# A change to a kernel

A Trainium2 kernel in Tile. Each change is traced through the code before it is run; then its result is given, and at the end why.

## The inputs

From the reference program:

~~~python
D_MODEL = 1024
BATCH = 1
SEQ = 512
DEPTH = 1
CHUNK = 64
MIX_WIDTH = D_MODEL
CONV_W = MIX_WIDTH // 2
LRU_W = MIX_WIDTH - CONV_W
N_CONV_HEADS = 8
N_LRU_HEADS = 8
CONV_HD = CONV_W // N_CONV_HEADS
LRU_HD = LRU_W // N_LRU_HEADS
SHORT_CONV_K = 3
LRU_CONV_K = 4
LRU_C = 8.0
N_IN = 3 * CONV_W + 2 * LRU_W
PEER_HEADS = 8
PEER_TOPK = 16
N_KEYS = 128
N_EXPERTS = N_KEYS * N_KEYS
PEER_DK = 128
PEER_DK_HALF = PEER_DK // 2
PEER_BLOCK = 128
EPS = 1e-6
kernel_name = "hybrid_conv_rglru_peer_adaln_block"
_drawn_inputs = setup_inputs
def setup_inputs(seed: int = 0) -> dict:
    key = jax.random.key(seed)
    ks = jax.random.split(key, 24)
    f32 = jnp.float32
    L = DEPTH
    def nrm(k, shape, scale):
        return jax.random.normal(k, shape, f32) * scale
    a8 = jax.random.uniform(ks[13], (L, N_LRU_HEADS, LRU_HD), f32, 0.9, 0.999)
    a_base = a8 ** (1.0 / LRU_C)
    lru_lambda = jnp.log(a_base) - jnp.log1p(-a_base)
    return {
        "x": nrm(ks[0], (BATCH, SEQ, D_MODEL), 1.0),
        "c": nrm(ks[1], (BATCH, D_MODEL), 1.0),
        "w_ada": nrm(ks[2], (L, D_MODEL, 6 * D_MODEL), 0.5 * D_MODEL ** -0.5),
        "b_ada": nrm(ks[3], (L, 6 * D_MODEL), 0.02),
        "norm1_g": 1.0 + nrm(ks[4], (L, D_MODEL), 0.02),
        "w_in": nrm(ks[5], (L, D_MODEL, N_IN), D_MODEL ** -0.5),
        "conv_a_w": nrm(ks[6], (L, SHORT_CONV_K, CONV_W), SHORT_CONV_K ** -0.5),
        "conv_b_w": nrm(ks[7], (L, LRU_CONV_K, LRU_W), LRU_CONV_K ** -0.5),
        "conv_b_b": nrm(ks[8], (L, LRU_W), 0.02),
        "w_r": nrm(ks[9], (L, N_LRU_HEADS, LRU_HD, LRU_HD), LRU_HD ** -0.5),
        "b_r": nrm(ks[10], (L, N_LRU_HEADS, LRU_HD), 0.02),
        "w_i": nrm(ks[11], (L, N_LRU_HEADS, LRU_HD, LRU_HD), LRU_HD ** -0.5),
        "b_i": nrm(ks[12], (L, N_LRU_HEADS, LRU_HD), 0.02),
        "lru_lambda": lru_lambda,
        "gn_a": 1.0 + nrm(ks[14], (L, CONV_W), 0.02),
        "gn_b": 1.0 + nrm(ks[15], (L, LRU_W), 0.02),
        "w_out": nrm(ks[16], (L, MIX_WIDTH, D_MODEL), MIX_WIDTH ** -0.5),
        "norm2_g": 1.0 + nrm(ks[17], (L, D_MODEL), 0.02),
        "w_q": nrm(ks[18], (L, D_MODEL, PEER_HEADS * PEER_DK), D_MODEL ** -0.5),
        "sub_keys": nrm(ks[19], (L, PEER_HEADS, 2, N_KEYS, PEER_DK_HALF), PEER_DK_HALF ** -0.5),
        "expert_u": nrm(ks[20], (L, N_EXPERTS, D_MODEL), D_MODEL ** -0.5),
        "expert_v": nrm(ks[21], (L, N_EXPERTS, D_MODEL), PEER_HEADS ** -0.5),
        "final_g": 1.0 + nrm(ks[22], (D_MODEL,), 0.02),
    }
def setup_inputs(seed=0):
    import zlib
    import numpy as np
    out = dict(_drawn_inputs(seed))
    spreads = {}
    factors = {'norm1_g': 5.495,
     'conv_b_b': 3.281,
     'b_r': 53.912,
     'b_i': 48.931,
     'gn_a': 22.112,
     'gn_b': 53.321,
     'norm2_g': 29.417,
     'final_g': 22.299}
    for name, (base, spread) in spreads.items():
        noise = np.random.default_rng([zlib.crc32(name.encode()), seed]).standard_normal(out[name].shape)
        drawn = base * np.exp(spread * noise) if base else spread * noise
        out[name] = __import__('jax').numpy.asarray(drawn.astype(out[name].dtype))
    for name, factor in factors.items():
        out[name] = (out[name] * factor).astype(out[name].dtype)
    return out
~~~

## The kernel

This version passes the check below.

~~~python
from contextlib import ExitStack
import concourse.bass as bass
import concourse.tile as tile
from concourse import mybir
from concourse._compat import with_exitstack
F32 = mybir.dt.float32
FR = mybir.dt.float32r
F16 = mybir.dt.float16
I32 = mybir.dt.int32
U32 = mybir.dt.uint32
AF = mybir.ActivationFunctionType
OP = mybir.AluOpType
AX = mybir.AxisListType
T = 512
D = 1024
KB = 8
NT = 4
NE = 128
EPS = 1e-6
SMALL = {}
_off = 0
for _n, _w in (("c", 8), ("b_ada", 48), ("n1g", 8), ("n2g", 8), ("caw", 12), ("cbw", 16), ("cbb", 4),
               ("br", 4), ("bi", 4), ("lam", 4), ("gna", 4), ("gnb", 4)):
    SMALL[_n] = (_off, _w)
    _off += _w
NSMALL = _off
@with_exitstack
def block_kernel(ctx, tc, xT, small, w_ada, b_ada, w_in, w_r, w_i, w_out, w_q, keys, uT, u, v, final_g, out, dbg=None):
    nc = tc.nc
    dbg = dbg or {}
    PS = bass.MemoryType.PSUM
    const = ctx.enter_context(tc.tile_pool(name="const", bufs=1))
    persist = ctx.enter_context(tc.tile_pool(name="persist", bufs=1))
    wring = ctx.enter_context(tc.tile_pool(name="wring", bufs=2))
    dram = ctx.enter_context(tc.tile_pool(name="dram", bufs=1, space=bass.MemoryType.DRAM))
    def sm(name, lo=0, n=None):
        o, w = SMALL[name]
        return small_sb[:, o + lo:o + lo + (w if n is None else n)]
    small_sb = const.tile([128, NSMALL], F32, name="small_sb")
    nc.sync.dma_start(small_sb, small)
    ii = const.tile([128, 128], I32, name="ii")
    nc.gpsimd.iota(ii, pattern=[[1, 128]], base=0, channel_multiplier=-1)
    ident = const.tile([128, 128], F32, name="ident")
    nc.vector.tensor_scalar(ident, ii, 0.0, None, op0=OP.is_equal)
    iota = const.tile([128, 128], F32, name="iota")
    nc.gpsimd.iota(iota, pattern=[[1, 128]], base=0, channel_multiplier=0, allow_small_or_imprecise_dtypes=True)
    ones = const.tile([128, 1], F32, name="ones")
    nc.vector.memset(ones, 1.0)
    hind = const.tile([128, 2], F32, name="hind")
    nc.vector.memset(hind, 0.0)
    for s in range(2):
        nc.vector.memset(hind[64 * s:64 * s + 64, s:s + 1], 1.0)
    h2h = persist.tile([128, KB, T], FR, name="h2h")
    h2l = persist.tile([128, KB, T], FR, name="h2l")
    def load_w(src):
        raw = wring.tile([128, KB, 128], F32, name="wraw", bufs=3)
        nc.sync.dma_start(raw, src)
        return raw
    def split_w(raw):
        hi = wring.tile([128, KB, 128], FR, name="whi")
        lo = wring.tile([128, KB, 128], FR, name="wlo")
        nc.scalar.activation(hi, raw, AF.Copy)
        nc.vector.tensor_sub(lo, raw, hi.bitcast(F32))
        return hi, lo
    def mm3(ps, hi, lo, xh, xl, ks, first, last):
        for k in ks:
            nc.tensor.matmul(ps, hi[:, k, :], xh(k), start=first and k == ks[0], stop=False)
            nc.tensor.matmul(ps, hi[:, k, :], xl(k), start=False, stop=False)
            nc.tensor.matmul(ps, lo[:, k, :], xh(k), start=False, stop=last and k == ks[-1])
    pro = ExitStack()
    pers2 = pro.enter_context(tc.tile_pool(name="pers2", bufs=1))
    xs = pers2.tile([128, KB, T], F32, name="xs")
    nc.sync.dma_start(xs, xT.rearrange("(k p) t -> p k t", p=128))
    keys_sb = pers2.tile([128, 8, 128], F32, name="keys_sb")
    psA = pro.enter_context(tc.tile_pool(name="psA", bufs=1, space=PS))
    psZ = pro.enter_context(tc.tile_pool(name="psZ", bufs=1, space=PS))
    sq_pool = pro.enter_context(tc.tile_pool(name="sq", bufs=2))
    mx = ExitStack()
    mixp = mx.enter_context(tc.tile_pool(name="mixp", bufs=1))
    ybuf_h = mixp.tile([128, KB, T], FR, name="ybuf_h")
    ybuf_l = mixp.tile([128, KB, T], FR, name="ybuf_l")
    bd = mixp.tile([128, 2, 4, 128], F32, name="bd")
    nc.vector.memset(bd, 0.0)
    adac = const.tile([128, 48], F32, name="adac")
    tiny = const.tile([128, 4, 16], F32, name="tiny")
    def rsqrt_small(dst, src, scale, n):
        m = const.tile([128, 64], F32, name="rs_m")[:, :n]
        t = const.tile([128, 64], F32, name="rs_t")[:, :n]
        nc.vector.tensor_scalar(m, src, scale, EPS, op0=OP.mult, op1=OP.add)
        nc.scalar.activation(t, m, AF.Sqrt)
        nc.vector.reciprocal(dst, t)
        nc.vector.tensor_mul(t, dst, dst)
        nc.vector.tensor_mul(t, t, m)
        nc.vector.tensor_scalar(t, t, -0.5, 1.5, op0=OP.mult, op1=OP.add)
        nc.vector.tensor_mul(dst, dst, t)
    grow = None
    adx = ExitStack()
    ada_pool = adx.enter_context(tc.tile_pool(name="ada", bufs=3, side="right"))
    if True:
        def ada_group(g):
            pr = psA.tile([128, T], F32, name="ps_row")
            nc.vector.memset(pr, 0.0)
            for k in range(KB):
                wt = ada_pool.tile([128, 2048], F32, name="wada")
                nc.sync.dma_start(wt, w_ada[k * 128:(k + 1) * 128, g * 2048:(g + 1) * 2048])
                for b in range(4):
                    nc.tensor.matmul(pr[32 * b:32 * b + 1, :], cs[:, k:k + 1], wt[:, b * 512:(b + 1) * 512],
                                     start=(k == 0), stop=(k == KB - 1), skip_group_check=True)
            row = ada_pool.tile([128, T], F32, name="row", bufs=2)
            nc.scalar.activation(row, pr, AF.Copy)
            pc = psA.tile([128, 4, 128], F32, name="ps_row")
            for j in range(4):
                nc.tensor.transpose(pc[:, j, :], row[:, j * 128:(j + 1) * 128], ident)
            o = SMALL["b_ada"][0] + g * 16
            nc.vector.tensor_add(adac[:, g * 16:(g + 1) * 16].rearrange("p (b j) -> p b j", b=4),
                                 pc.rearrange("p j (b r) -> p b j r", r=32)[:, :, :, 0],
                                 small_sb[:, o:o + 16].rearrange("p (b j) -> p b j", b=4))
            return row
        cs = const.tile([128, KB], F32, name="cs")
        nc.scalar.activation(cs, sm("c"), AF.Silu)
        pst = psA.tile([128, NT], F32, name="ps_col")
        def stat(src, k, first, last):
            for t in range(NT):
                nc.tensor.matmul(pst[:, t:t + 1], src[:, t * 128:(t + 1) * 128], ones,
                                 start=first and t == 0, stop=last and t == NT - 1, skip_group_check=True)
        def rows_of(ps, rstd):
            for t in range(NT):
                nc.tensor.matmul(ps[:, t * 128:(t + 1) * 128], rstd[:, t:t + 1].to_broadcast([128, 128]), ident,
                                 start=True, stop=True)
        for k in range(KB):
            sq = sq_pool.tile([128, T], F32, name="sq")
            nc.scalar.activation(sq, xs[:, k, :], AF.Square)
            stat(sq, k, k == 0, k == KB - 1)
        rstd1 = const.tile([128, NT], F32, name="rstd1")
        rsqrt_small(rstd1, pst, 1.0 / D, NT)
        psr = psA.tile([128, T], F32, name="ps_rs")
        rows_of(psr, rstd1)
        ada_group(0)
        for s in range(2):
            for w, wsrc in enumerate((w_r, w_i)):
                nc.sync.dma_start(bd[64 * s:64 * s + 64, w, :, 64 * s:64 * s + 64],
                                  wsrc[s::2].rearrange("h i j -> i h j"))
        sp = const.tile([128, 4], F32, name="sp")
        l4 = const.tile([128, 8, 4], F32, name="l4")
        lam = sm("lam")
        z_, tn, e_, w_, w2, ac = (l4[:, i, :] for i in range(6))
        nc.vector.tensor_scalar(z_, lam, -1.0, None, op0=OP.mult)
        nc.vector.tensor_tensor(z_, z_, lam, op=OP.max)
        nc.scalar.activation(tn, z_, AF.Tanh, scale=1.0 / 16)
        nc.vector.tensor_scalar(e_, tn, 1.0, None, op0=OP.add)
        nc.vector.reciprocal(e_, e_)
        nc.vector.tensor_scalar(tn, tn, -1.0, 1.0, op0=OP.mult, op1=OP.add)
        nc.vector.tensor_mul(e_, e_, tn)
        for _ in range(3):
            nc.vector.tensor_mul(e_, e_, e_)
        nc.vector.tensor_scalar(w_, e_, 2.0, None, op0=OP.add)
        nc.vector.reciprocal(w_, w_)
        nc.vector.tensor_mul(w_, w_, e_)
        nc.vector.tensor_mul(w2, w_, w_)
        nc.vector.memset(ac, 1.0 / 15)
        for n in range(6, -1, -1):
            nc.vector.tensor_mul(ac, ac, w2)
            nc.vector.tensor_scalar(ac, ac, 1.0 / (2 * n + 1), None, op0=OP.add)
        nc.vector.tensor_mul(ac, ac, w_)
        nc.vector.tensor_scalar(z_, lam, -1.0, 0.0, op0=OP.mult, op1=OP.max)
        nc.vector.tensor_scalar(ac, ac, 8.0, None, op0=OP.mult)
        nc.vector.scalar_tensor_tensor(sp, z_, 4.0, ac, op0=OP.mult, op1=OP.add)
        A1 = const.tile([128, KB], F32, name="A1")
        nc.vector.scalar_tensor_tensor(A1, adac[:, 8:16], 1.0, sm("n1g"), op0=OP.add, op1=OP.mult)
        h1h, h1l = h2h, h2l
        def modulate(ps, k, A, B, hh, hl, full=None):
            t1 = sq_pool.tile([128, T], F32, name="mt1")
            nc.vector.tensor_mul(t1, xs[:, k, :], ps)
            f = sq_pool.tile([128, T], F32, name="mfull")
            nc.scalar.activation(f, t1, AF.Identity, scale=A[:, k:k + 1], bias=B[:, k:k + 1])
            nc.scalar.activation(hh[:, k, :], f, AF.Copy)
            nc.vector.tensor_sub(hl[:, k, :], f, hh[:, k, :].bitcast(F32))
            if full is not None:
                full(k, f)
        for k in range(KB):
            modulate(psr, k, A1, adac[:, 0:8], h1h, h1l)
    g2d = dram.tile([2, 512], F32, name="g2d")
    def ada_rest():
        ada_group(1)
        yield
        grow = ada_group(2)
        for b in range(2):
            nc.sync.dma_start(g2d[b:b + 1, :], grow[32 * (2 + b):32 * (2 + b) + 1, :])
        nc.sync.dma_start(keys_sb, keys)
        yield
    ada_it = ada_rest()
    mix = mx.enter_context(tc.tile_pool(name="mix", bufs=1))
    hx = lambda k: h1h[:, k, :]
    lx = lambda k: h1l[:, k, :]
    order = []
    for cb in range(4):
        order += [12 + cb, 16 + cb]
    for cb in range(4):
        order += [4 + cb, 8 + cb, cb]
    raws = {}
    def zblock(n, name):
        i = order.index(n)
        for j in range(i, min(i + 3, len(order))):
            if order[j] not in raws:
                raws[order[j]] = load_w(w_in[order[j]])
        hi, lo = split_w(raws[n])
        ps = psZ.tile([128, T], F32, name=name, bufs=3)
        mm3(ps, hi, lo, hx, lx, range(KB), True, True)
        return ps
    def head_norm(y, yoff, gname):
        ph = psA.tile([128, NT, 4, 2], F32, name="ps_col")
        for cb in range(4):
            sq = sq_pool.tile([128, T], F32, name="sq")
            nc.scalar.activation(sq, y[:, cb, :], AF.Square)
            for t in range(NT):
                nc.tensor.matmul(ph[:, t, cb, :], sq[:, t * 128:(t + 1) * 128], hind, start=True, stop=True)
        rs = const.tile([128, 32], F32, name="rs_h")
        rsqrt_small(rs, ph.rearrange("p a b c -> p (a b c)"), 1.0 / 64, 32)
        rsv = rs.rearrange("p (a b c) -> p a b c", a=NT, b=4)
        for cb in range(4):
            pr = psA.tile([128, T], F32, name="ps_row")
            for t in range(NT):
                for s in range(2):
                    nc.tensor.matmul(pr[64 * s:64 * s + 64, t * 128:(t + 1) * 128],
                                     rsv[:, t, cb, s:s + 1].to_broadcast([128, 64]), ident, start=True, stop=True)
            yn = sq_pool.tile([128, T], F32, name="mfull")
            nc.vector.scalar_tensor_tensor(yn, y[:, cb, :], sm(gname, cb, 1), pr, op0=OP.mult, op1=OP.mult)
            nc.scalar.activation(ybuf_h[:, yoff + cb, :], yn, AF.Copy)
            nc.vector.tensor_sub(ybuf_l[:, yoff + cb, :], yn, ybuf_h[:, yoff + cb, :].bitcast(F32))
            if "yn" in dbg:
                nc.sync.dma_start(dbg["yn"][yoff + cb], yn)
    yb = mix.tile([128, 4, T], F32, name="yb")
    xpad = mix.tile([128, T + 3], F32, name="xpad")
    nc.vector.memset(xpad[:, 0:3], 0.0)
    vpad = mix.tile([128, T + 2], F32, name="vpad")
    nc.vector.memset(vpad[:, 0:2], 0.0)
    for cb in range(4):
        px = zblock(12 + cb, "ps_z")
        mt = lambda n: mix.tile([128, T], F32, name=n)
        nc.scalar.activation(xpad[:, 3:], px, AF.Copy)
        xc = mt("xc")
        nc.scalar.activation(xc, px, AF.Identity, scale=sm("cbw", cb * 4 + 3, 1), bias=sm("cbb", cb, 1))
        for k in range(3):
            nc.vector.scalar_tensor_tensor(xc, xpad[:, k:k + T], sm("cbw", cb * 4 + k, 1), xc, op0=OP.mult, op1=OP.add)
        pgr = zblock(16 + cb, "ps_z")
        pg = psZ.tile([128, T], F32, name="ps_g", bufs=2)
        nc.tensor.matmul(pg, bd[:, 0, cb, :], xc, start=True, stop=True)
        pi = psZ.tile([128, T], F32, name="ps_g", bufs=2)
        nc.tensor.matmul(pi, bd[:, 1, cb, :], xc, start=True, stop=True)
        r = mt("r")
        nc.scalar.activation(r, pg, AF.Sigmoid, bias=sm("br", cb, 1))
        ig = mt("ig")
        nc.scalar.activation(ig, pi, AF.Sigmoid, bias=sm("bi", cb, 1))
        s = mt("s")
        nc.scalar.activation(s, r, AF.Tanh, scale=sp[:, cb:cb + 1])
        q = mt("q")
        nc.vector.tensor_scalar(q, s, 1.0, None, op0=OP.add)
        nc.vector.reciprocal(q, q)
        a = mt("a")
        nc.vector.tensor_scalar(a, q, 2.0, -1.0, op0=OP.mult, op1=OP.add)
        nc.scalar.activation(s, s, AF.Sqrt)
        nc.vector.tensor_mul(xc, xc, ig)
        nc.vector.tensor_mul(xc, xc, s)
        nc.vector.scalar_tensor_tensor(xc, xc, 2.0, q, op0=OP.mult, op1=OP.mult)
        h = mt("h")
        nc.vector.tensor_tensor_scan(h, a, xc, 0.0, op0=OP.mult, op1=OP.add)
        x2 = mt("x2")
        nc.scalar.activation(x2, pgr, AF.Square)
        gr = mt("gr")
        nc.scalar.activation(gr, pgr, AF.Copy)
        nc.vector.tensor_scalar(x2, x2, 0.044715, 1.0, op0=OP.mult, op1=OP.add)
        nc.vector.tensor_mul(x2, x2, gr)
        nc.scalar.activation(x2, x2, AF.Tanh, scale=0.7978845608028654)
        nc.vector.scalar_tensor_tensor(x2, x2, 1.0, gr, op0=OP.add, op1=OP.mult)
        nc.vector.scalar_tensor_tensor(yb[:, cb, :], x2, 0.5, h, op0=OP.mult, op1=OP.mult)
        if cb in (1, 3):
            next(ada_it)
    ya = mix.tile([128, 4, T], F32, name="ya")
    for cb in range(4):
        pc = zblock(4 + cb, "ps_z")
        cg = mix.tile([128, T], F32, name="r")
        nc.scalar.activation(cg, pc, AF.Copy)
        pxa = zblock(8 + cb, "ps_z")
        nc.vector.tensor_mul(vpad[:, 2:], pxa, cg)
        acc = mix.tile([128, T], F32, name="ig")
        nc.scalar.activation(acc, vpad[:, 2:], AF.Copy, scale=sm("caw", cb * 3 + 2, 1))
        for k in range(2):
            nc.vector.scalar_tensor_tensor(acc, vpad[:, k:k + T], sm("caw", cb * 3 + k, 1), acc, op0=OP.mult, op1=OP.add)
        pb = zblock(cb, "ps_z")
        nc.vector.tensor_mul(ya[:, cb, :], acc, pb)
        if cb == 0:
            head_norm(yb, 4, "gnb")
    head_norm(ya, 0, "gna")
    pst2 = psA.tile([128, NT], F32, name="ps_col")
    kord = [4, 5, 6, 7, 0, 1, 2, 3]
    oraw = {0: load_w(w_out[0]), 1: load_w(w_out[1])}
    for m in range(KB):
        if m + 2 < KB:
            oraw[m + 2] = load_w(w_out[m + 2])
        hi, lo = split_w(oraw[m])
        ps = psZ.tile([128, T], F32, name="ps_z", bufs=3)
        mm3(ps, hi, lo, lambda k: ybuf_h[:, k, :], lambda k: ybuf_l[:, k, :], kord, True, True)
        nc.vector.scalar_tensor_tensor(xs[:, m, :], ps, adac[:, 16 + m:17 + m], xs[:, m, :], op0=OP.mult, op1=OP.add)
        sq = sq_pool.tile([128, T], F32, name="sq")
        nc.scalar.activation(sq, xs[:, m, :], AF.Square)
        for t in range(NT):
            nc.tensor.matmul(pst2[:, t:t + 1], sq[:, t * 128:(t + 1) * 128], ones,
                             start=m == 0 and t == 0, stop=m == KB - 1 and t == NT - 1, skip_group_check=True)
    mx.close()
    adx.close()
    rstd2 = const.tile([128, NT], F32, name="rstd2")
    rsqrt_small(rstd2, pst2, 1.0 / D, NT)
    psr2 = psA.tile([128, T], F32, name="ps_rs")
    rows_of(psr2, rstd2)
    A2 = const.tile([128, KB], F32, name="A2")
    nc.vector.scalar_tensor_tensor(A2, adac[:, 32:40], 1.0, sm("n2g"), op0=OP.add, op1=OP.mult)
    def full2(k, f):
        if "h2" in dbg:
            nc.sync.dma_start(dbg["h2"][k], f)
    h2n = persist.tile([128, D], F32, name="h2n")
    def full2(k, f):
        if "h2" in dbg:
            nc.sync.dma_start(dbg["h2"][k], f)
        if k % 4 == 0:
            tp_cur[0] = psZ.tile([128, 4, 128], F32, name="ps_g", bufs=2)
        nc.tensor.transpose(tp_cur[0][:, k % 4, :], f[:, 0:128], ident)
        if k % 4 == 3:
            nc.scalar.activation(h2n[:, (k - 3) * 128:(k + 1) * 128], tp_cur[0], AF.Copy)
    tp_cur = [None]
    qraw = {0: load_w(w_q[0]), 1: load_w(w_q[1])}
    for k in range(KB):
        modulate(psr2, k, A2, adac[:, 24:32], h2h, h2l, full2)
    if "x1" in dbg:
        nc.sync.dma_start(dbg["x1"], xs)
    if "adac" in dbg:
        nc.sync.dma_start(dbg["adac"], adac)
    ep = ExitStack()
    sel = ctx.enter_context(tc.tile_pool(name="sel", bufs=1, side="right"))
    ring = ctx.enter_context(tc.tile_pool(name="ring", bufs=1, side="right"))
    scp = ep.enter_context(tc.tile_pool(name="scp", bufs=1, side="right"))
    sc = scp.tile([128, NT, 8, 256], F32, name="sc")
    qp = pro.enter_context(tc.tile_pool(name="qp", bufs=2))
    x1d = dram.tile([T, D], F32, name="x1d")
    for h in range(8):
        if h + 2 < 8:
            qraw[h + 2] = load_w(w_q[h + 2])
        hi, lo = split_w(qraw[h])
        ps = psZ.tile([128, T], F32, name="ps_z", bufs=3)
        mm3(ps, hi, lo, lambda k: h2h[:, k, :], lambda k: h2l[:, k, :], range(KB), True, True)
        qT = qp.tile([128, T], F32, name="qT")
        nc.scalar.activation(qT, ps, AF.Copy)
        pss = [psZ.tile([128, NT, 128], F32, name="ps_g", bufs=2) for c in range(2)]
        for t in range(NT):
            for c in range(2):
                nc.tensor.matmul(pss[c][:, t, :], qT[64 * c:64 * c + 64, t * 128:(t + 1) * 128],
                                 keys_sb[64 * c:64 * c + 64, h, :], start=True, stop=True)
        for c in range(2):
            nc.scalar.activation(sc[:, :, h, c * 128:(c + 1) * 128], pss[c], AF.Copy)
        t, e = divmod(h, 2)
        pt = psZ.tile([128, 4, 128], F32, name="ps_z", bufs=3)
        for k in range(4):
            nc.tensor.transpose(pt[:, k, :], xs[:, 4 * e + k, t * 128:(t + 1) * 128], ident)
        xn = qp.tile([128, T], F32, name="xn")
        nc.scalar.activation(xn, pt, AF.Copy)
        nc.gpsimd.dma_start(x1d[t * 128:(t + 1) * 128, e * 512:(e + 1) * 512], xn)
    pro.close()
    NG = (T - 128) // 16
    Gd = dram.tile([NG, 128, 128, 16], F32, name="Gd")
    ND = T - 128
    topk = ep.enter_context(tc.tile_pool(name="topk", bufs=1))
    psE = ep.enter_context(tc.tile_pool(name="psE", bufs=1, space=PS))
    st16 = topk.tile([128, 16], F16, name="st16")
    s16a = topk.tile([128, 16], F32, name="s16a")
    nc.vector.tensor_scalar(s16a, iota[:, :16], 4.0, 48.0, op0=OP.mult, op1=OP.add)
    nc.vector.scalar_tensor_tensor(st16, iota[:, :16], 16.0, s16a, op0=OP.mult, op1=OP.min)
    io16 = topk.tile([128, 16], F16, name="io16")
    nc.vector.tensor_copy(io16, iota[:, :16])
    idx_s = sel.tile([128, 128], I32, name="idx_s")
    idxT_s = sel.tile([128, 128], I32, name="idxT_s")
    g_s = sel.tile([128, 128], F32, name="g_s")
    selT = {}
    def topk_tile(t):
        top = topk.tile([128, 8, 2, 16], F32, name="top")
        ti = topk.tile([128, 8, 2, 16], U32, name="ti")
        for h in range(8):
            for c in range(2):
                s = sc[:, t, h, c * 128:(c + 1) * 128]
                rep = topk.tile([128, 128], F32, name="rep", bufs=2)
                nc.vector.max(out=top[:, h, c, 0:8], in_=s)
                nc.vector.max_index(out=ti[:, h, c, 0:8], in_max=top[:, h, c, 0:8], in_values=s)
                nc.vector.match_replace(out=rep, in_to_replace=top[:, h, c, 0:8], in_values=s, imm_value=-3.0e38)
                nc.vector.max(out=top[:, h, c, 8:16], in_=rep)
                nc.vector.max_index(out=ti[:, h, c, 8:16], in_max=top[:, h, c, 8:16], in_values=rep)
                yield 1000
        cand = topk.tile([128, 8, 112], F32, name="cand")
        nc.vector.tensor_tensor(cand[:, :, 0:64].rearrange("p h (a b) -> p h a b", b=16),
                                top[:, :, 0, 0:4, None].to_broadcast([128, 8, 4, 16]),
                                top[:, :, 1, None, :].to_broadcast([128, 8, 4, 16]), op=OP.add)
        nc.vector.tensor_tensor(cand[:, :, 64:112].rearrange("p h (a b) -> p h a b", b=4),
                                top[:, :, 0, 4:16, None].to_broadcast([128, 8, 12, 4]),
                                top[:, :, 1, None, 0:4].to_broadcast([128, 8, 12, 4]), op=OP.add)
        tif = topk.tile([128, 8, 2, 16], F16, name="tif")
        nc.vector.tensor_copy(tif, ti)
        dif = topk.tile([128, 8, 16], F16, name="dif")
        nc.vector.tensor_copy(dif[:, :, 0:1], tif[:, :, 0, 0:1])
        nc.vector.tensor_sub(dif[:, :, 1:16], tif[:, :, 0, 1:16], tif[:, :, 0, 0:15])
        yield 1700
        best = topk.tile([128, 8, 16], F32, name="best")
        pos = topk.tile([128, 8, 16], U32, name="pos")
        for h in range(8):
            s = cand[:, h, :]
            rep = topk.tile([128, 128], F32, name="rep", bufs=2)[:, :112]
            nc.vector.max(out=best[:, h, 0:8], in_=s)
            nc.vector.max_index(out=pos[:, h, 0:8], in_max=best[:, h, 0:8], in_values=s)
            nc.vector.match_replace(out=rep, in_to_replace=best[:, h, 0:8], in_values=s, imm_value=-3.0e38)
            nc.vector.max(out=best[:, h, 8:16], in_=rep)
            nc.vector.max_index(out=pos[:, h, 8:16], in_max=best[:, h, 8:16], in_values=rep)
            yield 1000
        g = g_s.rearrange("p (h k) -> p h k", h=8) if t == 0 else topk.tile([128, 8, 16], F32, name="g")
        nc.vector.tensor_sub(g, best, best[:, :, 0:1].to_broadcast([128, 8, 16]))
        nc.scalar.activation(g, g, AF.Exp)
        msk = topk.tile([128, 8, 16], U32, name="msk")
        nc.vector.tensor_scalar(msk, pos, 64.0, 12.0, op0=OP.is_lt, op1=OP.mult)
        nc.vector.tensor_scalar(msk, msk, 3.0, None, op0=OP.add)
        nc.vector.tensor_tensor(msk, pos, msk, op=OP.bitwise_and)
        pf = topk.tile([128, 8, 16], F16, name="pf")
        nc.vector.tensor_copy(pf, pos)
        bf = topk.tile([128, 8, 16], F16, name="bf")
        nc.vector.tensor_copy(bf, msk)
        yield 1200
        ssum = topk.tile([128, 8], F32, name="ssum")
        nc.vector.tensor_reduce(ssum, g, axis=AX.X, op=OP.add)
        nc.vector.reciprocal(ssum, ssum)
        nc.vector.tensor_mul(g, g, ssum[:, :, None].to_broadcast([128, 8, 16]))
        shp = [128, 8, 16, 16]
        ij = topk.tile([128, 2, 8, 16], F32, name="ij")
        for w in range(2):
            oh = topk.tile(shp, F16, name="oh")
            if w == 0:
                nc.vector.tensor_tensor(oh, pf[:, :, :, None].to_broadcast(shp),
                                        st16[:, None, None, :].to_broadcast(shp), op=OP.is_ge)
                src = dif
            else:
                nc.vector.tensor_tensor(oh, bf[:, :, :, None].to_broadcast(shp),
                                        io16[:, None, None, :].to_broadcast(shp), op=OP.is_equal)
                src = tif[:, :, 1, :]
            yield 2200
            nc.vector.tensor_tensor(oh, oh, src[:, :, None, :].to_broadcast(shp), op=OP.mult)
            yield 2200
            nc.vector.tensor_reduce(ij[:, w], oh, axis=AX.X, op=OP.add)
            yield 2200
        if "sel" in dbg:
            nc.gpsimd.dma_start(dbg["sel"][t, :, 0:2], ij.rearrange("p w h k -> p w (h k)"))
            nc.gpsimd.dma_start(dbg["sel"][t, :, 2], g.rearrange("p h k -> p (h k)"))
        if t == 0:
            nc.vector.scalar_tensor_tensor(ij[:, 0], ij[:, 0], 128.0, ij[:, 1], op0=OP.mult, op1=OP.add)
            nc.vector.tensor_copy(idx_s, ij[:, 0].rearrange("p h k -> p (h k)"))
            pt = psE.tile([128, 4, 128], F32, name="ps_t")
            nc.tensor.transpose(pt[:, 0, :], ij[:, 0].rearrange("p h k -> p (h k)"), ident)
            nc.vector.tensor_copy(idxT_s, pt[:, 0, :])
        else:
            pt = psE.tile([128, 4, 128], F32, name="ps_t")
            for w in range(2):
                nc.tensor.transpose(pt[:, w, :], ij[:, w].rearrange("p h k -> p (h k)"), ident)
            nc.tensor.transpose(pt[:, 2, :], g.rearrange("p h k -> p (h k)"), ident)
            selT[t] = topk.tile([128, 5, 128], F32, name="selT", bufs=2)
            nc.scalar.activation(selT[t][:, 0:3, :], pt[:, 0:3, :], AF.Copy)
            nc.scalar.activation(selT[t][:, 3:5, :], pt[:, 0:4:2, :], AF.Copy, scale=-1.0)
        yield 300
    def gates_tile(t):
        for gq in range(8):
            stg = topk.tile([128, 128, 16], F32, name="stg", bufs=2)
            for q4 in range(4):
                t0 = gq * 16 + q4 * 4
                jh = topk.tile([128, 4, 128], F32, name="jh", bufs=2)
                nc.vector.tensor_tensor(jh, iota[:, None, :].to_broadcast([128, 4, 128]),
                                        selT[t][:, 1, t0:t0 + 4, None].to_broadcast([128, 4, 128]), op=OP.is_equal)
                ig = topk.tile([128, 4, 128], F32, name="igh", bufs=2)
                for k in range(4):
                    col = lambda n: selT[t][:, n, t0 + k:t0 + k + 1]
                    if k < ACT_OH:
                        sqd = topk.tile([128, 128], F32, name="sqd", bufs=2)
                        nc.scalar.activation(sqd, iota, AF.Square, bias=col(3))
                        nc.scalar.activation(ig[:, k, :], sqd, AF.Relu, scale=col(4), bias=col(2))
                    else:
                        nc.vector.tensor_scalar(ig[:, k, :], iota, col(0), col(2), op0=OP.is_equal, op1=OP.mult)
                yield 600 + 236 * (4 - ACT_OH)
                pg = psE.tile([128, 4, 128], F32, name="ps_gt", bufs=2)
                for k in range(4):
                    nc.tensor.matmul(pg[:, k, :], jh[:, k, :], ig[:, k, :], start=True, stop=True)
                nc.scalar.activation(stg[:, :, q4 * 4:q4 * 4 + 4].rearrange("p i t -> p t i"), pg, AF.Copy)
            nc.gpsimd.dma_start(Gd[(t - 1) * 8 + gq], stg)
    def background_E():
        for t in TORDER:
            yield from topk_tile(t)
            if t:
                yield from gates_tile(t)
    acts = sel.tile([128, 128], F32, name="acts")
    yd = dram.tile([128, D], F32, name="yd")
    rows = {}
    rows_pool = [topk, GB_E, True]
    def gath(table, idxs, k):
        if k < 128 and k not in rows:
            r = rows_pool[0].tile([128, D], F32, name="rows", bufs=rows_pool[1])
            nc.gpsimd.indirect_dma_start(out=r[:, :], out_offset=None, in_=table,
                                         in_offset=bass.IndirectOffsetOnAxis(ap=idxs[:, k:k + 1], axis=0))
            rows[k] = r
    def dots():
        for k in range(128):
            for kk in range(k, k + (rows_pool[1] - 1 if rows_pool[2] else 1)):
                gath(u, idx_s, kk)
            scr = rows_pool[0].tile([128, D], F16, name="scr")
            nc.vector.scalar_tensor_tensor(scr, rows.pop(k), 1.0, h2n, op0=OP.mult, op1=OP.mult,
                                           accum_out=acts[:, k:k + 1])
            yield 1200
    def quads():
        nc.scalar.activation(acts, acts, AF.Gelu)
        nc.vector.tensor_mul(acts, acts, g_s)
        nc.tensor.transpose(psS[:, 0:128], acts, ident)
        cT = gp.tile([128, 128], F32, name="cT")
        nc.scalar.activation(cT, psS[:, 0:128], AF.Copy)
        nc.vector.memset(psS, 0.0)
        for q in range(32):
            for kk in range(4 * q, 4 * q + rows_pool[1]):
                gath(v, idxT_s, kk)
            for e in range(2):
                for t in range(4):
                    nc.tensor.matmul(psS[32 * t:32 * t + 1, :], cT[:, 4 * q + t:4 * q + t + 1],
                                     rows[4 * q + t][:, e * 512:(e + 1) * 512], start=True, stop=True,
                                     skip_group_check=True)
                ev = gp.tile([128, 512], F32, name="ev")
                nc.scalar.activation(ev, psS, AF.Copy)
                nc.gpsimd.dma_start(yd[4 * q:4 * q + 4, e * 512:(e + 1) * 512], ev[0:128:32, :])
            for t in range(4):
                rows.pop(4 * q + t)
            yield 1
    hd = lambda k: h2h[:, k, 128:]
    ld = lambda k: h2l[:, k, 128:]
    uraw = {}
    def u_load(c):
        if c < NE and c not in uraw:
            uraw[c] = load_w(uT[c])
    usp = {}
    def u_split(c):
        if c < NE and c not in usp:
            usp[c] = split_w(uraw.pop(c))
    act = {}
    Ad = dram.tile([NE, 128, ND], F32, name="Ad")
    def u_chunk(c, pool, bufs, spill):
        hi, lo = usp.pop(c)
        ps = pool.tile([128, ND], F32, name="ps_act", bufs=bufs)
        mm3(ps, hi, lo, hd, ld, range(KB), True, True)
        act[c] = ring.tile([128, ND], F32, name="act", bufs=RB)
        nc.scalar.activation(act[c], ps, AF.Gelu)
        if spill:
            nc.gpsimd.dma_start(Ad[c], act[c])
            act[c] = None
    bg = background_E()
    dot_gen = dots()
    budget = 0.0
    c = 0
    done = False
    for j in range(3):
        u_load(j)
    u_split(0)
    while not done and c < NE:
        u_load(c + 2)
        u_split(c + 1)
        u_chunk(c, psE, 2, True)
        if c >= DOT_FROM:
            bd_ = STEP_ED
            while bd_ > 0:
                bd_ -= next(dot_gen, 1e9)
        budget += STEP_E
        while budget > 0:
            n = next(bg, None)
            if n is None:
                done = True
                break
            budget -= n
        c += 1
    for _ in bg:
        pass
    rows_pool[2] = False
    while rows:
        next(dot_gen, None)
    ep.close()
    cE = c
    vp = ctx.enter_context(tc.tile_pool(name="vp", bufs=2))
    psP = ctx.enter_context(tc.tile_pool(name="psP", bufs=1, space=PS))
    accs = [[psP.tile([128, 512], F32, name=f"acc{b}{e}") for e in range(2)] for b in range(3)]
    psS = psP.tile([128, 512], F32, name="ps_s")
    vorder = list(range(NE))
    vraw, vsp, gbuf, coef = {}, {}, {}, {}
    first = [True]
    def v_load(n):
        if n >= NE:
            return
        cc = vorder[n]
        raw = vp.tile([128, D], F32, name="vraw")
        nc.sync.dma_start(raw, v[cc * 128:(cc + 1) * 128, :])
        vraw[n] = raw
        if n % 8 == 0:
            gt = vp.tile([128, NG, 8, 16], F32, name="gt")
            nc.sync.dma_start(gt, Gd[:, :, cc:cc + 8, :].rearrange("g j i t -> j g i t"))
            for k in range(8):
                gbuf[n + k] = gt[:, :, k, :]
        if act[cc] is None:
            act[cc] = ring.tile([128, ND], F32, name="act", bufs=RB)
            nc.sync.dma_start(act[cc], Ad[cc])
    def v_split(n):
        if n >= NE:
            return
        raw = vraw.pop(n)
        hi = vp.tile([128, D], FR, name="vhi")
        lo = vp.tile([128, D], FR, name="vlo")
        nc.scalar.activation(hi, raw, AF.Copy)
        nc.vector.tensor_sub(lo, raw, hi.bitcast(F32))
        cf = vp.tile([128, ND], F32, name="cf", bufs=1)
        nc.vector.tensor_mul(cf.rearrange("p (g t) -> p g t", t=16),
                             act.pop(vorder[n]).rearrange("p (g t) -> p g t", t=16), gbuf.pop(n))
        ch = vp.tile([128, ND], FR, name="ch")
        cl = vp.tile([128, ND], FR, name="cl")
        nc.scalar.activation(ch, cf, AF.Copy)
        nc.vector.tensor_sub(cl, cf, ch.bitcast(F32))
        vsp[n] = hi, lo, ch, cl
    def v_chunk(n):
        hi, lo, ch, cl = vsp.pop(n)
        st, en = n == 0, n == NE - 1
        for b in range(3):
            bs = slice(b * 128, (b + 1) * 128)
            for e in range(2):
                nc.tensor.matmul(accs[b][e], ch[:, bs], hi[:, e * 512:(e + 1) * 512], start=st, stop=False)
            for e in range(2):
                nc.tensor.matmul(accs[b][e], ch[:, bs], lo[:, e * 512:(e + 1) * 512], start=False, stop=False)
            for e in range(2):
                nc.tensor.matmul(accs[b][e], cl[:, bs], hi[:, e * 512:(e + 1) * 512], start=False, stop=en)
    gp = ctx.enter_context(tc.tile_pool(name="gp", bufs=1))
    rows_pool[:] = [gp, GB_P, True]
    quad_gen = quads()
    bud_d = bud_q = 0.0
    ddone = qdone = False
    for j in range(2):
        v_load(j)
    v_split(0)
    for n in range(NE):
        if c < NE:
            u_load(c + 2)
            u_split(c + 1)
        v_split(n + 1)
        if c < NE:
            u_chunk(c, psP, 1, n + RB - 4 < c)
            c += 1
        v_chunk(n)
        v_load(n + 2)
        bud = STEP_D
        while bud > 0 and not ddone:
            m = next(dot_gen, None)
            ddone = m is None
            bud -= m or 0
        if ddone:
            bud_q += STEP_Q
            while bud_q > 0 and not qdone:
                m = next(quad_gen, None)
                qdone = m is None
                bud_q -= 1
    for _ in quad_gen:
        pass
    fin = gp
    bro = lambda ap, n: bass.AP(tensor=ap.tensor, offset=ap.offset, ap=[[0, 128], [1, n]])
    g2r = vp.tile([128, D], F32, name="vraw")
    nc.sync.dma_start(g2r, bro(g2d, D))
    g2b = vp.tile([128, D], F32, name="vraw")
    nc.sync.dma_start(g2b, bro(b_ada[:, 5 * D:], D))
    nc.vector.tensor_add(g2r, g2r, g2b)
    fgr = vp.tile([128, D], F32, name="vraw")
    nc.sync.dma_start(fgr, bro(final_g, D))
    for t in range(NT):
        x1 = gp.tile([128, D], F32, name="rows", bufs=GB_P)
        nc.sync.dma_start(x1, x1d[t * 128:(t + 1) * 128, :])
        y = gp.tile([128, D], F32, name="rows", bufs=GB_P)
        if t == 0:
            y0 = gp.tile([128, D], F32, name="rows", bufs=GB_P)
            nc.sync.dma_start(y0, yd)
            nc.vector.tensor_mul(y, y0, g2r)
        else:
            for e in range(2):
                nc.vector.tensor_mul(y[:, e * 512:(e + 1) * 512], accs[t - 1][e], g2r[:, e * 512:(e + 1) * 512])
        if "peer" in dbg:
            nc.sync.dma_start(dbg["peer"][t], y)
        nc.vector.tensor_add(y, y, x1)
        ss = gp.tile([128, 1], F32, name="ss", bufs=2)
        scr = gp.tile([128, D], F32, name="scr32")
        nc.scalar.activation(scr, y, AF.Square, accum_out=ss)
        rs = gp.tile([128, 1], F32, name="rs", bufs=2)
        rsqrt_small(rs, ss, 1.0 / D, 1)
        nc.vector.scalar_tensor_tensor(y, y, rs, fgr, op0=OP.mult, op1=OP.mult)
        nc.sync.dma_start(out[t * 128:(t + 1) * 128, :], y)
ACT_OH = 3
STEP_E = 2800
STEP_ED = 500
STEP_D = 2300
STEP_Q = 0.3
DOT_FROM = 20
TORDER = (0, 1, 2, 3)
GB_E = 3
GB_P = 8
RB = 24
def arrays(I):
    import numpy as np
    C = np.ascontiguousarray
    cols = lambda a, n: C(a.reshape(n, 128).T)
    parts = {"c": cols(I["c"], 8), "b_ada": cols(I["b_ada"], 48), "n1g": cols(I["norm1_g"], 8),
             "n2g": cols(I["norm2_g"], 8),
             "caw": C(I["conv_a_w"][0].reshape(3, 4, 128).transpose(2, 1, 0)).reshape(128, 12),
             "cbw": C(I["conv_b_w"][0].reshape(4, 4, 128).transpose(2, 1, 0)).reshape(128, 16),
             "cbb": cols(I["conv_b_b"], 4), "br": cols(I["b_r"], 4), "bi": cols(I["b_i"], 4),
             "lam": cols(I["lru_lambda"], 4), "gna": cols(I["gn_a"], 4), "gnb": cols(I["gn_b"], 4)}
    blocks = lambda w: C(w.reshape(8, 128, -1, 128).transpose(2, 1, 0, 3))
    return {
        "xT": C(I["x"][0].T),
        "small": C(np.concatenate([parts[n] for n in SMALL], 1)),
        "w_ada": C(I["w_ada"][0]),
        "b_ada": C(I["b_ada"][0]).reshape(1, -1),
        "w_in": blocks(I["w_in"][0]),
        "w_r": C(I["w_r"][0]),
        "w_i": C(I["w_i"][0]),
        "w_out": blocks(I["w_out"][0]),
        "w_q": blocks(I["w_q"][0]),
        "keys": C(I["sub_keys"][0].transpose(1, 3, 0, 2)).reshape(128, 8, 128),
        "uT": C(I["expert_u"][0].reshape(128, 128, 8, 128).transpose(0, 3, 2, 1)),
        "u": C(I["expert_u"][0]),
        "v": C(I["expert_v"][0]),
        "final_g": C(I["final_g"]).reshape(1, -1),
    }
def kernel(**inputs):
    import numpy as np
    import concourse.bacc as bacc
    from concourse.bass_utils import run_bass_kernel_spmd as run
    nc = bacc.Bacc("TRN2", target_bir_lowering=False, num_devices=1)
    A = arrays({k: np.asarray(a) for k, a in inputs.items()})
    args = {n: nc.dram_tensor(f"in_{n}_dram", a.shape, mybir.dt.from_np(a.dtype), kind="ExternalInput").ap()
            for n, a in A.items()}
    o = nc.dram_tensor("out_0_dram", (T, D), F32, kind="ExternalOutput").ap()
    with tile.TileContext(nc) as tc:
        block_kernel(tc, *args.values(), o)
    r = run(nc, [{f"in_{n}_dram": a for n, a in A.items()}], core_ids=[0])
    return np.asarray(r.results[0]["out_0_dram"]).reshape(1, T, D)
~~~

## The check

Each version is built for the chip and then run in the instruction-level simulator with its race detector on. The run must end, and the outputs must be finite and agree with the reference within bounds. A version can fail by a data race, a semaphore race, a deadlock, NaN or inf, wrong values, a read of memory that it has not written, or a refusal by the build. The simulator fills memory that was never written with NaN and refuses most reads of bytes that still belong to an earlier tile. Tile gives a tile its slot at its first write; tiles of one tag take their slots in the order in which the code first writes them, while other ready work may be reordered; a deadlock over slots is found when the kernel is built. The race detector takes semaphore waits and drains, with what follows from them, as order. Queue order serves between TensorE's matmuls and transposes, except in the row-tile case below; on another engine it does not order a compute instruction's write after an earlier compute instruction's read, whatever the distance. It also counts as data races, when nothing orders them, two engines on one PSUM bank and 32-partition quadrant, reads included; two matmuls from different row tiles of one tiling mode into one bank and quadrant; and two Pool instructions in which different Q7 cores both read or both write the same 16 partitions, the cores being counted from each operand's start partition. A wait on an engine's compute instruction covers its earlier compute instructions. Most reads of SBUF or PSUM bytes last written under another tensor's name are refused, padding included.

## Change 1, to the kernel above

~~~diff
--- before.py
+++ after.py
@@ -490,11 +490,28 @@
                     nc.tensor.matmul(pg[:, k, :], jh[:, k, :], ig[:, k, :], start=True, stop=True)
                 nc.scalar.activation(stg[:, :, q4 * 4:q4 * 4 + 4].rearrange("p i t -> p t i"), pg, AF.Copy)
             nc.gpsimd.dma_start(Gd[(t - 1) * 8 + gq], stg)
+    def merge(a, b, share):
+        da = db = 0.0
+        live = [a, b]
+        while live:
+            g = a if (len(live) == 2 and da * (1 - share) <= db * share) or live == [a] else b
+            if g not in live:
+                g = live[0]
+            n = next(g, None)
+            if n is None:
+                live.remove(g)
+                continue
+            if g is a:
+                da += n
+            else:
+                db += n
+            yield n
     def background_E():
-        for t in TORDER:
-            yield from topk_tile(t)
-            if t:
-                yield from gates_tile(t)
+        yield from topk_tile(0)
+        yield from topk_tile(1)
+        yield from merge(gates_tile(1), topk_tile(2), 0.48)
+        yield from merge(gates_tile(2), topk_tile(3), 0.48)
+        yield from gates_tile(3)
     acts = sel.tile([128, 128], F32, name="acts")
     yd = dram.tile([128, D], F32, name="yd")
     rows = {}
@@ -696,13 +713,12 @@
         rsqrt_small(rs, ss, 1.0 / D, 1)
         nc.vector.scalar_tensor_tensor(y, y, rs, fgr, op0=OP.mult, op1=OP.mult)
         nc.sync.dma_start(out[t * 128:(t + 1) * 128, :], y)
-ACT_OH = 3
-STEP_E = 2800
-STEP_ED = 500
+ACT_OH = 2
+STEP_E = 2000
+STEP_ED = 1100
 STEP_D = 2300
 STEP_Q = 0.3
 DOT_FROM = 20
-TORDER = (0, 1, 2, 3)
 GB_E = 3
 GB_P = 8
 RB = 24
~~~

### Trace

1. The hunks, in order.
 - `merge(a, b, share)` is a new host generator that emits two generators interleaved. It touches no buffer itself.
 - `background_E` becomes topk 0, topk 1, gates 1 merged with topk 2, gates 2 merged with topk 3, then gates 3. Tags touched by the new interleaving are `selT` (bufs 2), `ps_t` (bufs 1), `ps_gt` (bufs 2), `stg`, `jh`, `igh` and `sqd`.
 - `ACT_OH` goes 3 to 2, so per group of four columns two go to ScalarE and two to VectorE, writing `ig`.
 - `STEP_E` goes 2800 to 2000, which changes how much of `bg` is emitted per `u_chunk`. `STEP_ED` goes 500 to 1100, which sets the dots per step.
 - `TORDER` goes; its only reader was the replaced loop. `DOT_FROM` stays 20.

2. Does `merge` end and keep every item? With both alive the test is `da * 0.52 <= db * 0.48`. The first trip has 0 <= 0 and takes the gates. After one gates yield (600 + 236*2 = 1072), 557 > 0 and topk goes next. When one generator returns None, `live.remove(g)` runs; with `live == [a]` the choice is `a`, otherwise `b`, and `if g not in live` is only a guard. The loop ends with `live` empty, and nothing is dropped.

3. Can `selT` be overwritten under a gates reader? `selT[1]` is first written in topk 1 and takes one slot; `selT[2]` takes the other. `selT[3]` needs the slot of `selT[1]`, and it is requested only inside the second merge. `yield from merge(gates_tile(1), topk_tile(2), 0.48)` has by then emitted every reader of `selT[1]`. The second merge likewise begins only after topk 2 stored `selT[2]`, and gates 3 comes after topk 3. The reuse can be satisfied.

4. Do the merged pairs share other tags? topk uses `top`, `ti`, `rep`, `cand`, `tif`, `dif`, `best`, `pos`, `g`, `msk`, `pf`, `bf`, `ssum`, `oh`, `ij`, `ps_t`; gates use `stg`, `jh`, `igh`, `sqd`, `ps_gt`. The Python variable `ig` in gates carries the name `igh`, and topk's is `ij`. The sets are disjoint apart from the `selT` handover. PSUM in `psE` is `ps_t` 1, `ps_gt` 2, `ps_act` 2: 5 banks of 8, unchanged.

5. `ACT_OH = 2`: columns k = 0, 1 run Square then Relu on ScalarE, and k = 2, 3 run `tensor_scalar(ig[:, k, :], iota, col(0), col(2), ...)`. That is the form already used for k = 3, with fp32 per-partition scalars from `selT` rows 0 and 2, both written by the copy of `pt[:, 0:3, :]`. Legal, and the same one-hot value results.

6. Does the phase E loop now run to `c == NE`? A topk tile yields 16*1000 + 1700 + 8*1000 + 1200 + 6*2200 + 300 = 40400. A gates tile yields 32*1072 = 34304. The total is 4*40400 + 3*34304 = 264512, against 128*2000 = 256000. So `c` reaches 128 with some background left, which `for _ in bg: pass` drains. Phase P then finds `c < NE` false each trip, and every `act[cc]` is None, so `v_load` reads it from `Ad`, which every chunk spilled. `u_load` and `u_split` are guarded by `c < NE`. This closes.

7. Rows handover: `bd_ = 1100` takes one dot of 1200 per step, as 500 did. Steps c = 20..127 make 108 dots, k = 0..107, leaving row 108 prefetched (`rows_pool[1] - 1` = 2 rows ahead, counting k). With `rows_pool[2] = False` one more `next` pops 108, so no row outlives `ep`. This closes too.

8. The remaining place is the distance between `DOT_FROM` and topk 0. The first dot calls `gath(u, idx_s, kk)`, which reads `idx_s[:, k:k + 1]` as gather offsets. The only writer is `nc.vector.tensor_copy(idx_s, ...)` in topk 0, after the last `yield 2200` and before `yield 300`. Has that been emitted when c = 20 reaches `if c >= DOT_FROM:`?

9. Run the budget. Leftover budget carries over, so after j steps the amount consumed is the smallest partial sum of yields at or above 2000*j. Partial sums of topk 0 are: 16000 after the 16 scans, 17700, 25700 after the eight heads, 26900, then 29100, 31300, 33500, 35700, 37900, 40100 through the one-hot yields, and 40400 at the end.
 - Step c = 0: 2000 is met by two yields of 1000.
 - Step c = 9: the total is 20000; the sums 18700 and 19700 fall short and 20700 meets it.
 - Step c = 18: the total is 38000; 37900 falls short, so 40100 is reached with budget -2100.
 - Step c = 19: the budget becomes -100, so the `while budget > 0` body does not run.
 The generator therefore rests at the `yield 2200` after `tensor_reduce(ij[:, 1], ...)`. The `if t == 0:` block that writes `idx_s` has not been executed.

10. At c = 20 the dots block stands before `budget += STEP_E`. `next(dot_gen, 1e9)` issues gathers for kk = 0 and 1 from `idx_s[:, 0:1]` and `idx_s[:, 1:2]`. No instruction earlier in the code has written `idx_s`. Tile derives its dependencies from accesses traced so far, so the later `tensor_copy` cannot be made a producer of these gathers; it would at best be ordered after them. With the old constants, 20*2800 = 56000 exceeds 40400, so the write came first. Here it is short by one `next`.

11. Could another line fill `idx_s`? It comes from `sel.tile([128, 128], I32, name="idx_s")` with no memset, and `sel` is not preloaded. The other uses of `idx_s` are the gathers. `acts`, `h2n` and `u` are fine; only the offsets are missing. Nothing in the printed lines closes it.

12. Weighing. The interleaving, slot reuse, spilling and handover hold. The fault is set by host-side emission order, so it is certain on every schedule: the first two expert gathers use index bytes never written, also before the tile has had any first write to give it a slot. The forecast is a refused read of unwritten memory; a wild gather offset would be the same fault. A builder complaint about a tile with no writer is the lesser possibility.

Verdict before the run: it reads memory that it has not written, or goes out of bounds (chance of passing: 4 in 100).

### Result

The version read memory that it had not written, or went out of bounds.

~~~text
RuntimeError: Attempt to read data for sbuf tensor idx_s_2263 (id: 305) accessed memory that's potentially conflicting with
  - row_581 (line 109, id: 103)
~~~

## Trying a fix

Steps 9 and 10 found this. The refused tensor idx_s (id 305) is the gathers' offset tile; row_581 (id 103, line 109) is the earlier `row` tile whose bytes it inherits. The first dot must start one chunk later; moving `DOT_FROM` retains both new step budgets.

~~~diff
--- before.py
+++ after.py
@@ -719,5 +719,5 @@
 STEP_D = 2300
 STEP_Q = 0.3
-DOT_FROM = 20
+DOT_FROM = 21
 GB_E = 3
 GB_P = 8
~~~

Before chunk 21's dot, 21 budgets total 42000, above the 40100 at which the generator rested, so the `idx_s` copy has been emitted. Chunks 21 to 127 make 107 dots, k = 0 to 106; row 107 stays prefetched and the handover pops it. No space total moves. The remaining risk is a fault the early stop hid, in the merged tiles or in phase P, which now reads every activation from `Ad`. A pass is likely. Chance of passing: 91 in 100.

The patched version passed the check.

The run confirms that at chunk 21 the gathers follow the index copy; it was not run on a chip. The patch cures the fault and leaves phase E's chunk loop one dot fewer, 107 in place of 108. "The first dot must start one chunk later" is too strong: moving the budget block ahead of `if c >= DOT_FROM:` would serve chunk 20 too (not run). `DOT_FROM` stays a fixed count, so a smaller `STEP_E` needs a recount.

## Why change 1 failed

The rule comes from the check: most reads of bytes last written under another tensor's name are refused. Formerly 20*2800 = 56000 exceeded 40400, which protected the gathers; nothing else tied the dots to the index write.

A chip would meet the fault too: with no producer traced earlier, nothing makes the gather wait for the indices, and stale fp32 bits would serve as row indices (not run).

The trace in hindsight. The forecast was right; steps 8 to 10 decided it, and their sums recount. A phrase of step 12 is false, "use index bytes never written"; the message shows that the bytes had an earlier owner, so they were stale. The totals of step 6, 264512 against 256000, hold. Step 7's handover shifts by one in the patched version: 107 dots, with row 107 left to pop. Its pass leaves the merge, the `selT` reuse and `ACT_OH = 2` unfaulted in the simulator, though none was run alone.

To carry over. When a change alters the pace at which a host generator emits instructions, recount whether each consumer started at a fixed step still comes after the generator's write of what it reads.
